# A change to a kernel

A Trainium2 kernel in raw Bass. Each change is traced through the code before it is run; then its result is given, and at the end why.

## The inputs

From the reference program:

~~~python
D_MODEL = 2048
BATCH = 1
SEQ = 256
DEPTH = 2
N_EVEN = (DEPTH + 1) // 2
N_ODD = DEPTH // 2
EPS = 1e-6
ROPE_BASE = 10000.0
S5_WIDTH = 512
S5_GROUP = 16
S5_GROUPS = S5_WIDTH // S5_GROUP
S5_STATE = 64
RET_HEADS = 6
RET_HEAD_DIM = 256
RET_WIDTH = RET_HEADS * RET_HEAD_DIM
RET_CHUNK = 128
EVEN_IN = S5_WIDTH + 4 * RET_WIDTH
MLA_HEADS = 16
MLA_NOPE = 128
MLA_ROPE = 64
MLA_V = 128
MLA_Q_RANK = 512
MLA_KV_RANK = 512
MLA_DOWN = MLA_Q_RANK + MLA_KV_RANK + MLA_ROPE
ATTN_BLOCK = 128
D_FF = 5632
CONV_WIDTH = 3
kernel_name = "hybrid_s5_retention_mla_convffn"
~~~

The reference program's inputs, by name, type and shape:

~~~text
x: float32 [1, 256, 2048]
ln_mix_even: float32 [1, 2048]
w_in_even: float32 [1, 2048, 6656]
s5_lambda_re: float32 [1, 32, 64]
s5_lambda_im: float32 [1, 32, 64]
s5_log_dt: float32 [1, 32]
s5_b_re: float32 [1, 32, 64, 16]
s5_b_im: float32 [1, 32, 64, 16]
s5_c_re: float32 [1, 32, 16, 64]
s5_c_im: float32 [1, 32, 16, 64]
s5_d: float32 [1, 512]
s5_glu_w: float32 [1, 512, 512]
s5_glu_b: float32 [1, 512]
ret_norm: float32 [1, 1536]
w_out_even: float32 [1, 2048, 2048]
ln_mix_odd: float32 [1, 2048]
mla_w_down: float32 [1, 2048, 1088]
mla_q_norm: float32 [1, 512]
mla_w_uq: float32 [1, 512, 3072]
mla_kv_norm: float32 [1, 512]
mla_w_ukv: float32 [1, 512, 4096]
w_out_odd: float32 [1, 2048, 2048]
ln_ffn: float32 [2, 2048]
ffn_w_up: float32 [2, 2048, 11264]
ffn_conv_w: float32 [2, 3, 11264]
ffn_conv_b: float32 [2, 11264]
ffn_w_down: float32 [2, 5632, 2048]
ln_final: float32 [2048]
~~~

## The kernel

This version passes the check below. Parts that the changes do not touch are left out, as marked.

~~~python
import math
from contextlib import ExitStack
import numpy as np
import concourse.bass as bass
from concourse import mybir
P = 128
T = 256
D = 2048
KD = D // P
S5W, S5G, S5H, S5P = 512, 32, 16, 64
RH, RD = 6, 256
MH, MN, MR, MV = 16, 128, 64, 128
RANK = 512
KR = RANK // P
DFF = 5632
FS = DFF // 256
# ... lines 17 to 22 stand in the diff
_c = 0
for _n, _w in (("g_even", KD), ("g_odd", KD), ("g_ffn", 2 * KD), ("g_fin", KD), ("ret", 2 * RH), ("d", KR),
               ("glub", KR), ("qn", KR), ("kvn", KR), ("lre", KD), ("lim", KD), ("ldt", KD)):
# ... lines 26 to 37 left out
def at(c, s=0, r=None):
    return c if r is None else r * s + c
def build(nc, A, out):
    fp32, f32r, i32 = mybir.dt.float32, mybir.dt.float32r, mybir.dt.int32
    ALU, ACT, AX = mybir.AluOpType, mybir.ActivationFunctionType, mybir.AxisListType
    ds = bass.ds
    f = lambda ap: ap.bitcast(fp32)
    ctx = ExitStack()
    with ctx:
        def sb(name, shape, dt=fp32, c=ctx):
            return c.enter_context(nc.sbuf_tensor(name, shape, dt))
        def sem(name):
            return ctx.enter_context(nc.semaphore(name))
        H = sb("H", [P, KD, T])
        XS = sb("XS", [P, KD, 2 * T], f32r)
# ... lines 53 to 57 left out
        ident = sb("ident", [P, P])
        ones = sb("ones", [P, P])
        sums = sb("sums", [P, 4, T])
        rn = sb("rn", [P, T])
        txn = sb("txn", [P, 2, 2, T])
        sq = sb("sq", [P, 2, T])
        rtok = sb("rtok", [P, 2])
        mark = sb("mark", [P, 1])
        nwt = sb("nwt", [P, 3, T])
        even = ExitStack()
        YE = sb("YE", [P, 12, 2 * T], f32r, even)
        s5o = ExitStack()
        E = sb("E", [P, 2, 2, 2, T], fp32, s5o)
        s5o.close()
        Y5 = sb("Y5", [P, KR, 2 * T], f32r, even)
        cosR = sb("cosR", [P, T], fp32, even)
        sinR = sb("sinR", [P, T], fp32, even)
        dec = sb("dec", [P, T], fp32, even)
        KRo = sb("KRo", [P, 2, T], fp32, even)
        QRo = sb("QRo", [P, 2, T], fp32, even)
        Vr = sb("Vr", [P, 2, T], fp32, even)
        Gr = sb("Gr", [P, 2, T], fp32, even)
        Pm = sb("Pm", [P, T + P], fp32, even)
        kq = sb("kq", [P, 2, T], fp32, even)
        S = sb("S", [P, 3, 2, 2, T], fp32, even)
        sB, sT1, sT2 = S[:, 0], S[:, 1], S[:, 2]
        gluw = S[:, :, :, :, :].rearrange("p a b c t -> p (a b c t)")[:, 0:KR * S5W]\
            .rearrange("p (k n) -> p k n", k=KR)
        g1 = sb("g1", [P, 2, 2, T // 2], fp32, even)
        g2 = sb("g2", [P, 2, 2, T // 2], fp32, even)
        U = sb("U", [P, KR, T], fp32, even)
        BT = sb("BT", [P, KR, 2, P], fp32, even)
        Bst = sb("Bst", [P, 2, P], fp32, even)
        Cst = sb("Cst", [P, 4, 2, 32], fp32, even)
        Ust = sb("Ust", [P, T], fp32, even)
# ... lines 93 to 99 stand in the diff
        pt = Ef[:, 0:32 * KD].rearrange("p (n c) -> p n c", c=KD)
# ... lines 101 to 106 stand in the diff
                    for g in (g1, g2))
        odd = ExitStack()
        YO = sb("YO", [P, KD, 2 * T], f32r, odd)
# ... lines 110 to 139 left out
        XF = sb("XF", [P, KD, T], fp32, ffn)
        ffn.close()
        rnb = rn[:, :].unsqueeze(1).broadcast_to([P, 2, T])
        FINAL_DVE = 5
        PS = ctx.enter_context(nc.psum_tensor("PS", [P, 8, 512], fp32))
# ... lines 145 to 151 left out
        small_in = sem("small_in")
# ... lines 153 to 170 left out
        def _(sp):
# ... lines 172 to 195 left out
            with sp.Fori(0, 12) as r:
                for i in range(4):
                    load(4 + i, 4, r, A["w_in"][ds(r * 4 + (4 + i), 1), :, :].rearrange("a p n -> p (a n)"), 2048)
# ... lines 199 to 206 left out
            with sp.Fori(0, 3) as r:
                for i in range(2):
                    load(u0 + 2 * i + 4, 4, r, A["w_uq"][ds(r * 2 + (i + 2), 1), :, :].rearrange("a p n -> p (a n)"), 1536)
                    load(u0 + 2 * i + 5, 4, r,
                         A["w_ukv"][ds(r * 2 + (i + 2), 1), :, :].rearrange("a p n -> p (a n)"), 2048)
# ... lines 212 to 226 left out
        bt_ready = sem("bt_ready")
# ... lines 228 to 230 left out
        pm_ready = sem("pm_ready")
        o_done = sem("o_done")
        osq_ready = sem("osq_ready")
# ... lines 234 to 239 stand in the diff
        yl_ready = sem("yl_ready")
        dec_in = sem("dec_in")
        cst_in = sem("cst_in")
        staged = sem("staged")
        cneg_ready = sem("cneg_ready")
        bu_done = sem("bu_done")
        bu_copied = sem("bu_copied")
        w_ready = sem("w_ready")
        z_ready = sem("z_ready")
# ... lines 249 to 253 left out
        glu_sig = sem("glu_sig")
# ... lines 255 to 292 left out
        def _(act):
# ... lines 294 to 312 left out
            def round_x(n, j, s=0, r=None):
                act.wait_ge(xt_ready, at(8 * n + j + 1, s, r))
                x = XS[:, 2 * j:2 * j + 2, :] if r is None else XS[:, ds(r * (2 * s) + 2 * j, 2), :]
                act.activation(x[:, :, 0:T], txn[:, j % 2, :, :], ACT.Copy).then_inc(xh_ready, 1)
            def root(n):
                act.wait_ge(var_ready, n + 1)
                act.activation(nwt[:, 1, :], nwt[:, 0, :], ACT.Sqrt).then_inc(sd_ready, 1)
# ... lines 320 to 323 left out
            act.dma_start(vec[:, :], A["vec"]).then_inc(small_in, 16)
            for c in range(4):
# ... lines 326 to 333 left out
                if c == 1:
                    act.dma_start(ident[:, :], A["ident"]).then_inc(small_in, 16)
                    act.dma_start(sB[:, :, :, :].rearrange("p a b t -> p (a b t)"), A["s5b"]).then_inc(even_loads, 16)
# ... lines 337 to 342 left out
            def even_head(r, h0, s5, glu=False):
                p0, e0 = 8 + 16 * h0, 2 + 4 * h0
                H_ = lambda c, s: at(c + s * h0, s, r)
                S_ = lambda c, s: at(c + s * (h0 - 1), s, r)
                def load_c():
                    if h0 > 1:
                        act.wait_ge(c_done, S_(0, 2))
                    act.dma_start(Cst[:, :, :, :].rearrange("p a b c -> p (a b c)"),
                                  A["s5c"][h0 - 1, :, :] if r is None else
                                  A["s5c"][ds(r + (h0 - 1), 1), :, :].rearrange("a p n -> p (a n)")).then_inc(cst_in, 16)
                def bu_copy(m):
# ... lines 354 to 360 stand in the diff
                act.dma_start(dec[:, :], A["dec"][h0, :, :] if r is None else
# ... lines 362 to 371 stand in the diff
                        act.wait_ge(c_done, 8)
                        act.dma_start(gluw, A["gluw"]).then_inc(gluw_in, 16)
                if h0:
                    round_y(r, h0 - 1)
                if glu:
                    act.wait_ge(y5_ready, 4)
                    act.activation(U[:, :, :], U[:, :, :], ACT.Gelu_apprx_tanh).then_inc(ge_ready, 1)
# ... lines 379 to 386 stand in the diff
                if h0 == 0:
                    act.wait_ge(bt_psum, 8)
                    for b in range(2):
                        act.activation(BT[:, 2 * b:2 * b + 2, :, :].rearrange("p a b c -> p (a b c)"),
                                       PS[:, 6 + b, :], ACT.Copy).then_inc(bt_ready, 1)
                if glu:
                    act.wait_ge(small_in, 32)
# ... lines 394 to 397 left out
                    ins.then_inc(glu_sig, 1)
                for i in range(4):
                    split(p0 + 16 + i, 16, r)
                    if i == 1:
                        act.wait_ge(o_done, H_(1, 1))
                        act.activation(sq[:, :, :], PS[:, 5, :].rearrange("p (a t) -> p a t", a=2),
                                       ACT.Square).then_inc(osq_ready, 1)
                    if glu and i == 1:
                        act.wait_ge(glu_mul, 1)
# ... lines 407 to 413 stand in the diff
                act.wait_ge(yt_ready, at(g + 1, 1, r))
                dsty = YE[:, 2 * g:2 * g + 2, 0:T] if r is None else YE[:, ds(r * 2 + 2 * g, 2), 0:T]
                act.activation(dsty, txn[:, 0, :, :], ACT.Copy).then_inc(yh_ready, 1)
# ... lines 417 to 433 left out
            def feed_forward(layer, n, p0, e0):
                for half in range(2):
# ... lines 436 to 438 left out
                    def up(r, j0, kinds, first, last=False):
# ... lines 440 to 460 left out
                        if r is None:
# ... lines 462 to 496 left out
            def csquare(j):
# ... lines 498 to 500 left out
                act.activation(txn[:, j % 2, :, :], C8[:, 2 * j:2 * j + 2, :], ACT.Square).then_inc(csq_ready, 1)
            def croot(w):
                act.wait_ge(cvar_ready, w + 1)
                act.activation(nwt[:, 1, :], nwt[:, 0, :], ACT.Sqrt).then_inc(csd_ready, 1)
# ... lines 505 to 592 left out
        def _(dve):
            V = nc.vector
            def split(p, s, r, kind="std"):
# ... lines 596 to 598 left out
                V.tensor_tensor(lo[:, p % SLOTS, 0:n], raw[:, u % SLOTS, off:off + n], f(hi[:, p % SLOTS, 0:n]),
                                ALU.subtract).then_inc(lo_ready, 1)
# ... lines 601 to 603 left out
            def add_residual(p_end, e, sp_, se, r, j0, n=None):
                dve.wait_ge(piece_done, at(p_end, sp_, r))
                b = pair(e)
                h = H[:, 2 * j0:2 * j0 + 2, :] if r is None else H[:, ds(r * 4 + 2 * j0, 2), :]
                V.tensor_tensor(h, h, PS[:, b:b + 2, 0:T], ALU.add).then_inc(bank_free, 1)
                if n == 4:
                    dve.drain()
                    if r is None and j0 == 7:
                        V.tensor_tensor(lot[:, :, :], h, h, ALU.mult).then_inc(last_sq, 1)
                    for t in range(2):
                        c = VEC["g_fin"] + 2 * j0 + t
                        ht, g, k = ((H[:, 2 * j0 + t, :], vec[:, c:c + 1], XF[:, 2 * j0 + t, :]) if r is None else
                                    (H[:, ds(r * 4 + (2 * j0 + t), 1), :].rearrange("p a t -> p (a t)"),
                                     vec[:, ds(r * 4 + c, 1)],
                                     XF[:, ds(r * 4 + (2 * j0 + t), 1), :].rearrange("p a t -> p (a t)")))
                        V.tensor_scalar(k, ht, g, None, ALU.mult)
                elif n is not None:
# ... lines 621 to 623 left out
            def x_pair(n, j, r=None):
                c = (VEC["g_even"], VEC["g_ffn"], VEC["g_odd"], VEC["g_ffn"] + KD)[n] + 2 * j
                for t in range(2):
                    if r is None:
                        h, g = H[:, 2 * j + t, :], vec[:, c + t:c + t + 1]
                    else:
                        h, g = H[:, ds(r * 4 + (2 * j + t), 1), :].rearrange("p a t -> p (a t)"), vec[:, ds(r * 4 + (c + t), 1)]
                    ins = V.tensor_scalar(txn[:, j % 2, t, :], h, g, None, ALU.mult)
                ins.then_inc(xt_ready, 1)
            def x_low(n, j, r=None):
                dve.wait_ge(xh_ready, at(8 * n + j + 1, 2, r))
                x = XS[:, 2 * j:2 * j + 2, :] if r is None else XS[:, ds(r * 4 + 2 * j, 2), :]
                V.tensor_tensor(x[:, :, T:2 * T], txn[:, j % 2, :, :], f(x[:, :, 0:T]), ALU.subtract).then_inc(xl_ready, 1)
            rn2 = rn[:, :].unsqueeze(1).broadcast_to([P, 2, T])
            def scale_banks(d, p_end, e, sp_=0, r=None):
                dve.wait_ge(piece_done, at(p_end, sp_, r))
                b = pair(e)
                V.tensor_tensor(d, PS[:, b:b + 2, 0:T], rn2, ALU.mult).then_inc(bank_free, 1)
# ... lines 642 to 654 stand in the diff
            def root(n):
                dve.wait_ge(sum_done, n + 1)
                inv_rms(PS[:, 7, 0:T], D, var_ready, sd_ready, n + 1)
# ... lines 658 to 661 left out
            def lambda_squared():
                lre, lim = (vec[:, VEC[k]:VEC[k] + KD] for k in ("lre", "lim"))
# ... lines 664 to 666 left out
                V.tensor_tensor(pt[:, 13, :], pt[:, 12, :], pt[:, 13, :], ALU.add)
                dve.drain()
                V.reciprocal(pt[:, 12, :], pt[:, 13, :])
# ... lines 670 to 672 left out
            def ts(o, a, s1, s2, o1, o2=None):
                if o2 is None:
# ... lines 675 to 681 left out
            def s5_angles():
                th, cs, sn, a, b, c = (col(i) for i in (2, 3, 4, 5, 6, 7))
                dve.wait_ge(th_ready, 1)
                ts(a, th, 2.0 / math.pi, MAGIC, ALU.mult, ALU.add)
                ts(a, a, -MAGIC, None, ALU.add)
# ... lines 687 to 693 left out
                stt(b, a, -parts[0], th, ALU.mult, ALU.add)
                for v in parts[1:]:
                    stt(b, a, -v, b, ALU.mult, ALU.add)
                tt(c, b, b, ALU.mult)
                ts(sn, c, 1.0 / 362880, None, ALU.mult)
                for k in (-5040, 120, -6):
                    stt(sn, sn, 1.0 / k, c, ALU.add, ALU.mult)
                stt(sn, sn, 1.0, b, ALU.add, ALU.mult)
# ... lines 702 to 705 left out
            def s5_phasor():
# ... lines 707 to 722 left out
                V.tensor_tensor(ph[:, 0, 1, :], e_, g_, ALU.add).then_inc(ph_ready, 1)
# ... lines 724 to 738 left out
            def s5_b():
# ... lines 740 to 747 left out
                V.tensor_tensor(o[:, 1], o[:, 1], w[:, 0], ALU.add).then_inc(bb_ready, 1)
                dve.drain()
            V.memset(ones[:, :], 1.0).then_inc(ones_set, 1)
            dve.wait_ge(small_in, 16)
# ... lines 752 to 771 left out
            def even_head(r, h0, s5, glu=False):
                p0, e0 = 8 + 16 * h0, 2 + 4 * h0
                H_ = lambda c, s: at(c + s * h0, s, r)
                S_ = lambda c, s: at(c + s * (h0 - 1), s, r)
                def rotate(d, p_end, e):
# ... lines 777 to 779 left out
                    ra, rb = txn[:, 0], txn[:, 1]
                    V.tensor_tensor(ra, PS[:, b:b + 2, 0:T], cosR[:, :].unsqueeze(1).broadcast_to([P, 2, T]), ALU.mult)
                    V.tensor_tensor(rb, PS[:, b:b + 2, 0:T], sinR[:, :].unsqueeze(1).broadcast_to([P, 2, T]),
                                    ALU.mult).then_inc(bank_free, 1)
                    dve.drain()
                    V.tensor_tensor(d[:, 0, :], ra[:, 0], rb[:, 1], ALU.subtract)
                    V.tensor_tensor(d[:, 1, :], ra[:, 1], rb[:, 0], ALU.add).then_inc(kq_ready, 1)
                def scan(k):
                    dve.wait_ge(w_ready, S_(k + 1, 2))
                    for ri in range(2):
                        for m in range(2):
                            V.tensor_tensor_scan(sT1[:, ri, m, :], magst[:, m:m + 1].broadcast_to([P, T]),
                                                 sB[:, ri, m, :], 0.0, ALU.mult, ALU.add)
                    dve.drain()
                    eb = E[:, k]
                    V.tensor_tensor(sT2, sT1, eb[:, 0:1].broadcast_to([P, 2, 2, T]), ALU.mult)
                    V.tensor_tensor(sB, sT1, eb[:, 1:2].broadcast_to([P, 2, 2, T]), ALU.mult)
                    dve.drain()
                    V.tensor_tensor(sT1[:, 0], sT2[:, 0], sB[:, 1], ALU.subtract)
                    V.tensor_tensor(sT1[:, 1], sT2[:, 1], sB[:, 0], ALU.add).then_inc(z_ready, 1)
                def y5():
                    dve.wait_ge(c_done, S_(0, 2))
                    k = h0 - 2
                    u = U[:, k, :] if r is None else U[:, ds(r + k, 1), :].rearrange("p a t -> p (a t)")
                    c = VEC["d"] + k
                    V.scalar_tensor_tensor(out=u, in0=u, scalar=vec[:, c:c + 1] if r is None else vec[:, ds(r + c, 1)],
                                           in1=PS[:, 6, 0:T], op0=ALU.mult, op1=ALU.add).then_inc(y5_ready, 1)
                for i in range(4):
                    if h0 and i == 0:
                        gate_and_variance(r, h0 - 1)
                    split(p0 + 4 + i, 16, r)
                    if h0 == 0:
# ... lines 812 to 818 stand in the diff
                if h0:
                    y_low(r, h0 - 1)
# ... lines 821 to 827 stand in the diff
                dve.wait_ge(v_ready, H_(1, 1))
                V.tensor_scalar(Vr[:, 1, :], PS[:, pair(e0 + 2) + 1, 0:T], rtok[:, 1:2], None, ALU.mult).then_inc(bank_free, 1)
                dve.wait_ge(s_done, H_(1, 1))
                dve.wait_ge(dec_in, H_(16, 16))
                V.tensor_tensor(Pm[:, 0:T], PS[:, 4, 0:T], dec[:, :], ALU.mult)
                V.tensor_tensor(Pm[:, T:T + P], PS[:, 4, T:T + P], dec[:, 0:P], ALU.mult).then_inc(pm_ready, 1)
                if glu:
                    dve.wait_ge(glu_sig, 1)
                    V.tensor_tensor(sigs, sigs, U[:, :, :], ALU.mult).then_inc(glu_mul, 1)
                for i in range(4):
                    split(p0 + 16 + i, 16, r)
                    if s5 and i == 1:
                        scan(1)
                    if glu and i == 1:
# ... lines 842 to 867 stand in the diff
            with dve.Fori(0, 3) as r:
                even_head(r, 2, True)
            even_head(None, 5, False, True)
# ... lines 871 to 884 left out
            def feed_forward(layer, n, p0, e0):
                for half in range(2):
# ... lines 887 to 889 left out
                    def up(r, j0, kinds, first, last=False):
# ... lines 891 to 904 left out
                        for i in (1, 0):
                            for t in range(2):
                                V.scalar_tensor_tensor(out=cvo[:, 1, t, :], in0=apad[:, 1, t, i:T + i],
                                                       scalar=cws[:, 8 + 4 * t + i:9 + 4 * t + i], in1=cvo[:, 1, t, :],
                                                       op0=ALU.mult, op1=ALU.add)
# ... lines 910 to 919 left out
                        V.tensor_tensor(y[:, :, T:2 * T], hid[:, :, :], f(y[:, :, 0:T]), ALU.subtract).then_inc(hl_ready, 1)
# ... lines 921 to 956 left out
            def c_low(j):
                dve.wait_ge(ch_ready, j + 1)
                V.tensor_tensor(CS[:, 2 * j:2 * j + 2, T:2 * T], cn[:, j % 2, :, :], f(CS[:, 2 * j:2 * j + 2, 0:T]),
                                ALU.subtract).then_inc(cl_ready, 1)
# ... lines 961 to 1022 left out
            def attended_low(r, c0):
                dve.wait_ge(ah_ready, at(c0 + 1, 2, r))
                y = YO[:, 2 * c0:2 * c0 + 2, :] if r is None else YO[:, ds(r * 4 + 2 * c0, 2), :]
                V.tensor_tensor(y[:, :, T:2 * T], PS[:, 3, :].rearrange("p (a t) -> p a t", a=2), f(y[:, :, 0:T]),
                                ALU.subtract).then_inc(al_ready, 1)
# ... lines 1028 to 1063 left out
        def _(pool):
            G = nc.gpsimd
            def sum_squares(n, e, pairs=KD // 2):
# ... lines 1067 to 1077 left out
                G.memset(mark[:, :], 0.0).then_inc(ssq_ready, 1)
            def s5_magnitude():
# ... lines 1080 to 1092 left out
                def exp(o, z, a, b, c):
                    ts(o, z, -150.0, 130.0, ALU.max, ALU.min)
                    ts(a, o, 1.4426950408889634, MAGIC, ALU.mult, ALU.add)
                    ts(a, a, -MAGIC, None, ALU.add)
                    stt(b, a, -0.693359375, o, ALU.mult, ALU.add)
                    stt(b, a, 2.12194440e-4, b, ALU.mult, ALU.add)
                    ts(o, b, 1.0 / 5040, None, ALU.mult)
                    for k in (720, 120, 24, 6, 2, 1):
                        stt(o, o, 1.0 / k, b, ALU.add, ALU.mult)
                    ts(o, o, 1.0, None, ALU.add)
                    ts(b, a, -126.0, 127.0, ALU.max, ALU.min)
                    tt(a, a, b, ALU.subtract)
                    for e_ in (b, a):
                        ts(c, e_, 127.0, 8388608.0, ALU.add, ALU.mult)
                        G.tensor_copy(pti, c)
# ... lines 1108 to 1113 left out
                G.memset(mark[:, :], 0.0).then_inc(th_ready, 1)
            def s5_powers():
                a, b = col(20), col(21)
                pool.wait_ge(ph_ready, 1)
                for l in range(7):
                    pr, pi_ = ph[:, l, 0, :], ph[:, l, 1, :]
                    G.tensor_tensor(a, pr, pr, ALU.mult)
                    G.tensor_tensor(b, pi_, pi_, ALU.mult)
                    pool.drain()
                    G.tensor_tensor(ph[:, l + 1, 0, :], a, b, ALU.subtract)
                    pool.drain()
                    G.tensor_tensor(a, pr, pi_, ALU.mult)
                    pool.drain()
                    G.tensor_scalar(ph[:, l + 1, 1, :], a, 2.0, None, ALU.mult)
                    pool.drain()
            def double(e, n, lo_, cos_, sin_):
                pool.drain()
                c_, s_ = lo_
                G.tensor_tensor(c_, e[:, :, :, 0:n], cos_, ALU.mult)
                G.tensor_tensor(s_, e[:, :, :, 0:n], sin_, ALU.mult)
                pool.drain()
                G.tensor_tensor(e[:, 0, :, n:2 * n], c_[:, 0], s_[:, 1], ALU.subtract)
                G.tensor_tensor(e[:, 1, :, n:2 * n], c_[:, 1], s_[:, 0], ALU.add)
# ... lines 1137 to 1157 stand in the diff
                pool.wait_ge(bu_copied, at(m + 2, 4, r))
                if m:
                    pool.wait_ge(c_done, at(m // 2, 2, r))
                G.tensor_copy(magst[:, :], mag[:, m:m + 2] if r is None else mag[:, ds(r * 4 + m, 2)])
                e = E[:, k]
                G.tensor_tensor(sT1, sB, e[:, 0:1].broadcast_to([P, 2, 2, T]), ALU.mult)
                G.tensor_tensor(sT2, sB, e[:, 1:2].broadcast_to([P, 2, 2, T]), ALU.mult)
                pool.drain()
                G.tensor_tensor(sB[:, 0], sT1[:, 0], sT2[:, 1], ALU.add)
                G.tensor_tensor(sB[:, 1], sT1[:, 1], sT2[:, 0], ALU.subtract).then_inc(w_ready, 1)
            def stage(h0, r):
                if h0:
                    pool.wait_ge(bu_done, at(4 * h0, 4, r))
                if r is None:
                    G.tensor_copy(Bst[:, :, :], BT[:, h0, :, :])
                    G.tensor_copy(Ust[:, :], U[:, h0, :]).then_inc(staged, 1)
                else:
                    G.tensor_copy(Bst[:, :, :], BT[:, ds(r + h0, 1), :, :].rearrange("p a b c -> p (a b) c"))
                    G.tensor_copy(Ust[:, :], U[:, ds(r + h0, 1), :].rearrange("p a t -> p (a t)")).then_inc(staged, 1)
            def s5_chunk(h0, r):
# ... lines 1178 to 1182 left out
                G.tensor_tensor(Cst[:, :, 1, :], Cst[:, :, 1, :], minus[:, 0:1].unsqueeze(2).broadcast_to([P, 4, 32]),
# ... lines 1184 to 1186 left out
            G.memset(minus[:, :], -1.0)
            pool.wait_ge(small_in, 16)
# ... lines 1189 to 1191 left out
            pool.wait_ge(bt_ready, 2)
# ... lines 1193 to 1197 left out
            def feed_forward(layer, n, e0):
                for half in range(2):
# ... lines 1200 to 1204 left out
                    def convolve(r, j0):
# ... lines 1206 to 1209 left out
                        G.tensor_copy(cws[:, :], src).then_inc(cws_ready, 1)
# ... lines 1211 to 1221 left out
                        G.tensor_tensor(cvo[:, 0], cvo[:, 0], ctmp[:, 0], ALU.add).then_inc(cv_ready, 1)
# ... lines 1223 to 1235 left out
            for j in range(FINAL_DVE, 8):
                G.tensor_tensor(H[:, 2 * j:2 * j + 2, :], XF[:, 2 * j:2 * j + 2, :], rnb, ALU.mult).then_inc(fin_pool, 1)
        @block.tensor
        def _(pe):
            mm = nc.tensor.matmul
# ... lines 1241 to 1277 left out
            def norm_sum(n):
                pe.wait_ge(ssq_ready, n)
                mm(PS[:, 7, 0:T], ones[:, :], acc[:, 0, :], start=True, stop=False)
                ins = mm(PS[:, 7, 0:T], ones[:, :], acc[:, 1, :], start=False, stop=n < 4)
                if n == 4:
                    pe.wait_ge(last_sq, 1)
                    for t in range(2):
                        ins = mm(PS[:, 7, 0:T], ones[:, :], lot[:, t, :], start=False, stop=t == 1)
                ins.then_inc(sum_done, 1)
            def x_squares(c):
                pe.wait_ge(sq_ready, c + 1)
                for k in range(4):
                    ins = mm(PS[:, 7, 0:T], ones[:, :], (sT1, sT2)[c % 2][:, k // 2, k % 2, :], start=c == 0 and k == 0,
# ... lines 1291 to 1301 left out
            pe.wait_ge(small_in, 32)
            pe.wait_ge(bank_free, 1)
            for t in range(2):
                ins = mm(PS[:, 7, T + t:T + t + 1], rn[:, t * P:(t + 1) * P], ident[:, 0:1], start=True, stop=True)
            ins.then_inc(rt_done, 1)
            def b_transposed():
# ... lines 1308 to 1310 left out
                for k in range(KR):
                    for ri in range(2):
                        i = 2 * k + ri
                        ins = pe.transpose(PS[:, 6 + i // 4, (i % 4) * P:(i % 4 + 1) * P], ob[:, ri, k * P:(k + 1) * P],
                                           ident[:, :])
                ins.then_inc(bt_psum, 8)
            def even_head(r, h0, s5, glu=False):
# ... lines 1318 to 1354 stand in the diff
                        ins.then_inc(glu_done, 1)
                step(p0, e0, XSk, 16, 4, r, after=after_k)
                step(p0 + 4, e0 + 1, XSk, 16, 4, r, after=after_q)
                pe.wait_ge(bank_free, at(e0 + 1, 4, r))
                b = pair(e0 + 2)
                for i in range(4):
                    p = p0 + 8 + i
                    piece(p, 16, r)
                    for tt in range(2):
                        for k in range(4):
                            kk = 4 * i + k
                            xh = XS[:, kk, tt * P:(tt + 1) * P]
                            xl = XS[:, kk, T + tt * P:T + (tt + 1) * P]
                            wh, wl = hi[:, p % SLOTS, k * T:(k + 1) * T], lo[:, p % SLOTS, k * T:(k + 1) * T]
                            mm(PS[:, b + tt, 0:T], xh, wh, start=kk == 0, stop=False)
# ... lines 1370 to 1387 stand in the diff
                    ins = mm(PS[:, 4, T:T + P], KRo[:, k, P:T], QRo[:, k, P:T], start=k == 0, stop=k == 1)
                ins.then_inc(s_done, 1)
                def after_g(i):
                    if i == 1:
                        pe.wait_ge(pm_ready, H_(1, 1))
                        pe.wait_ge(v_ready, H_(1, 1))
# ... lines 1394 to 1399 stand in the diff
                                     start=False, stop=True)
# ... lines 1401 to 1410 stand in the diff
                even_head(r, 2, True)
            even_head(None, 5, False, True)
            YEk = lambda k: Y5[:, k, :] if k < KR else YE[:, k - KR, :]
# ... lines 1414 to 1420 left out
            def feed_forward(layer, n, p0, e0):
                for half in range(2):
# ... lines 1423 to 1434 left out
                    def down(i0, r):
                        pe.wait_ge(bank_free, at(ed + i0 - 1, 2, r))
                        for i in range(8):
# ... lines 1438 to 1440 left out
                            if r is None and i0 == 0 and u in (0, 2):
# ... lines 1442 to 1454 left out
                        down(2, r)
                        down(3, r)
# ... lines 1457 to 1462 stand in the diff
            feed_forward(0, 1, F0_P0, F0_E0)
            q = MD_P0
            def c_squares(j):
                pe.wait_ge(csq_ready, j + 1)
                for t in range(2):
                    ins = mm(PS[:, 6 + j // 2, 0:T], ones[:, :], txn[:, j % 2, t, :], start=j % 2 == 0 and t == 0,
                             stop=j % 2 == 1 and t == 1)
                ins.then_inc(csum_done, 1)
            for i in range(2):
# ... lines 1472 to 1476 left out
                for k in range(8):
                    kk = 8 * i + k
                    ins = project(pair(MD_E0), hi[:, pc % SLOTS, k * P:(k + 1) * P], lo[:, pc % SLOTS, k * P:(k + 1) * P],
                                  XS[:, kk, :], kk == 0, kk == KD - 1)
                ins.then_inc(piece_done, 1)
            def swap(x, bank, ready, count):
                pe.wait_ge(ready, count)
                mm(PS[:, bank, 0:T], swp[:, :], x, start=True, stop=True).then_inc(sw_done, 1)
# ... lines 1485 to 1605 left out
def kernel(**inputs):
# ... lines 1607 to 1612 left out
    def units(w, k, n):
        rows, cols = w.shape
# ... lines 1615 to 1650 left out
    for ri, n in enumerate(("re", "im")):
# ... lines 1652 to 1667 left out
~~~

## The check

Each version is built for the chip and then run in the instruction-level simulator with its race detector on. The run must end, and the outputs must be finite and agree with the reference within bounds. A version can fail by a data race, a semaphore race, a deadlock, NaN or inf, wrong values, a read of memory that it has not written, or a refusal by the build. The simulator fills memory that was never written with NaN and refuses most reads of bytes that still belong to an earlier tile.

## Change 1, to the kernel above

~~~diff
--- before.py
+++ after.py
@@ -17,6 +17,7 @@
 GS = FS // 2
 GK = 2 * GS
 EPS = 1e-6
+BU = (7, 4, 7, 5)
 MAGIC = 12582912.0
 SLOTS = 4
 VEC = {}
@@ -93,7 +94,7 @@
         ph = sb("ph", [P, 8, 2, KD], fp32, even)
         mag = sb("mag", [P, KD], fp32, even)
         minus = sb("minus", [P, 1], fp32, even)
-        phst = sb("phst", [P, 3, 2, 2], fp32, even)
+        E8 = sb("E8", [P, 2, KD, 8], fp32, even)
         magst = sb("magst", [P, 2], fp32, even)
         even.close()
         Ef = E[:, 1].rearrange("p a b t -> p (a b t)")
@@ -101,6 +102,7 @@
         col = lambda i: pt[:, i, :]
         pti = Ef[:, 32 * KD:33 * KD].bitcast(i32)
         sigs = sT2.rearrange("p a b t -> p (a b) t")
+        rdiag = sq[:, 0, :].rearrange("p (a n) -> p a n", a=2)
         acc, lot = sums[:, 0:2, :], sums[:, 2:4, :]
         E32 = sums[:, :, :].rearrange("p a t -> p (a t)").rearrange("p (a m n) -> p a m n", a=2, m=KD)
         g1m, g2m = (g[:, :, :, :].rearrange("p a b t -> p (a b t)").rearrange("p (a m n) -> p a m n", a=2, m=KD)
@@ -234,6 +236,8 @@
         osum_done = sem("osum_done")
         ovar_ready = sem("ovar_ready")
         osd_ready = sem("osd_ready")
+        diag_ready = sem("diag_ready")
+        ro_ready = sem("ro_ready")
         gs_ready = sem("gs_ready")
         yt_ready = sem("yt_ready")
         yh_ready = sem("yh_ready")
@@ -354,7 +358,7 @@
                     act.wait_ge(bu_done, S_(m + 1, 4))
                     if m % 2 == 0 and h0 - 1 + m > 0:
                         act.wait_ge(z_ready, S_(m // 2, 2))
-                    act.activation(sB[:, :, m % 2, :], PS[:, 7, :].rearrange("p (a t) -> p a t", a=2),
+                    act.activation(sB[:, :, m % 2, :], PS[:, BU[m], :].rearrange("p (a t) -> p a t", a=2),
                                    ACT.Copy).then_inc(bu_copied, 1)
                 if h0:
                     act.wait_ge(pm_ready, H_(0, 1))
@@ -362,10 +366,11 @@
                               A["dec"][ds(r + h0, 1), :, :].rearrange("a p n -> p (a n)")).then_inc(dec_in, 16)
                 for i in range(4):
                     split(p0 + 4 + i, 16, r)
+                    if s5 and i == 0:
+                        bu_copy(0)
+                        bu_copy(1)
                     if h0 and i == 0:
                         root_and_gate(r, h0 - 1)
-                    if s5 and i in (1, 2):
-                        bu_copy(i - 1)
                     if s5 and i == 2:
                         load_c()
                     if glu and i == 2:
@@ -379,8 +384,9 @@
                 splits(p0 + 8, 16, r)
                 for i in range(4):
                     split(p0 + 12 + i, 16, r)
-                    if s5 and i in (1, 2):
-                        bu_copy(i + 1)
+                    if s5 and i == 0:
+                        bu_copy(2)
+                        bu_copy(3)
                 act.wait_ge(piece_done, at(p0 + 12, 16, r))
                 act.wait_ge(bank_free, at(e0 + 2, 4, r))
                 act.activation(Vr[:, 0, :], PS[:, pair(e0 + 2), 0:T], ACT.Copy, scale=rtok[:, 0:1]).then_inc(v_ready, 1)
@@ -407,7 +413,7 @@
                         act.activation(Y5[:, :, 0:T], sigs, ACT.Copy).then_inc(glu_hi, 1)
             def root_and_gate(r, g):
                 act.wait_ge(ovar_ready, at(g + 1, 1, r))
-                act.activation(nwt[:, 1, :], nwt[:, 0, :], ACT.Sqrt).then_inc(osd_ready, 1)
+                act.activation(nwt[:, 1, 0:2], nwt[:, 0, 0:2], ACT.Sqrt).then_inc(osd_ready, 1)
                 act.wait_ge(bank_free, at(6 + 4 * g, 4, r))
                 act.activation(kq[:, :, :], Gr[:, :, :], ACT.Silu).then_inc(gs_ready, 1)
             def round_y(r, g):
@@ -642,13 +648,13 @@
             def inv_rms(psum, width, var_sem, sd_sem, count, out_=rn[:, :], tmp=nwt[:, 2, :]):
                 V.tensor_scalar(nwt[:, 0, :], psum, 1.0 / width, EPS, ALU.mult, ALU.add).then_inc(var_sem, 1)
                 dve.wait_ge(sd_sem, count)
-                newton(out_, tmp)
-            def newton(out_, tmp):
-                V.reciprocal(out_, nwt[:, 1, :])
+                newton(out_, tmp, nwt[:, 0, :], nwt[:, 1, :])
+            def newton(out_, tmp, var, sd):
+                V.reciprocal(out_, sd)
                 dve.drain()
                 V.tensor_tensor(tmp, out_, out_, ALU.mult)
                 dve.drain()
-                V.scalar_tensor_tensor(out=tmp, in0=tmp, scalar=-0.5, in1=nwt[:, 0, :], op0=ALU.mult, op1=ALU.mult)
+                V.scalar_tensor_tensor(out=tmp, in0=tmp, scalar=-0.5, in1=var, op0=ALU.mult, op1=ALU.mult)
                 dve.drain()
                 V.scalar_tensor_tensor(out=out_, in0=tmp, scalar=1.5, in1=out_, op0=ALU.add, op1=ALU.mult)
                 dve.drain()
@@ -812,7 +818,7 @@
                         (s5_angles, s5_phasor, s5_factor, s5_b)[i]()
                     if h0 and i == 0:
                         norm_head(r, h0 - 1)
-                    if h0 and i == 1:
+                    if h0 and i == 2:
                         head_output(r, h0 - 1)
                 if h0 > 1:
                     y5()
@@ -821,7 +827,7 @@
                 rotate(KRo, p0 + 4, e0)
                 for i in range(4):
                     split(p0 + 8 + i, 16, r)
-                    if s5 and i == 1:
+                    if s5 and i == 0:
                         scan(0)
                 rotate(QRo, p0 + 8, e0 + 1)
                 splits(p0 + 12, 16, r)
@@ -842,26 +848,32 @@
                         dve.wait_ge(glu_hi, 1)
                         V.tensor_tensor(Y5[:, :, T:2 * T], sigs, f(Y5[:, :, 0:T]), ALU.subtract).then_inc(glu_lo, 1)
             def gate_and_variance(r, g):
+                dve.wait_ge(osum_done, at(g + 1, 1, r))
+                V.tensor_scalar(nwt[:, 0, 0:2], PS[:, 6, T:T + 2], 1.0 / RD, EPS, ALU.mult, ALU.add).then_inc(ovar_ready, 1)
                 scale_banks(Gr[:, :, :], 24 + 16 * g, 5 + 4 * g, 16, r)
-                dve.wait_ge(osum_done, at(g + 1, 1, r))
-                V.tensor_scalar(nwt[:, 0, :], PS[:, 4, 0:T], 1.0 / RD, EPS, ALU.mult, ALU.add).then_inc(ovar_ready, 1)
             def norm_head(r, g):
                 dve.wait_ge(osd_ready, at(g + 1, 1, r))
-                newton(ro, sq[:, 0, :])
+                newton(nwt[:, 2, 0:2], nwt[:, 2, 2:4], nwt[:, 0, 0:2], nwt[:, 1, 0:2])
+                for tt_ in range(2):
+                    ins = V.tensor_scalar(rdiag[:, tt_, :], ident[:, :], nwt[:, 2, tt_:tt_ + 1], None, ALU.mult)
+                ins.then_inc(diag_ready, 1)
             def head_output(r, g):
+                dve.wait_ge(gs_ready, at(g + 1, 1, r))
                 for t in range(2):
                     c = VEC["ret"] + 2 * g + t
                     wcol = vec[:, c:c + 1] if r is None else vec[:, ds(r * 2 + c, 1)]
                     V.scalar_tensor_tensor(out=txn[:, 0, t, :], in0=PS[:, 5, t * T:(t + 1) * T], scalar=wcol,
-                                           in1=ro, op0=ALU.mult, op1=ALU.mult)
+                                           in1=kq[:, t, :], op0=ALU.mult, op1=ALU.mult)
                 dve.drain()
-                dve.wait_ge(gs_ready, at(g + 1, 1, r))
-                V.tensor_tensor(txn[:, 0, :, :], txn[:, 0, :, :], kq[:, :, :], ALU.mult).then_inc(yt_ready, 1)
+                dve.wait_ge(ro_ready, at(g + 1, 1, r))
+                V.tensor_tensor(txn[:, 0, :, :], txn[:, 0, :, :], ro.unsqueeze(1).broadcast_to([P, 2, T]),
+                                ALU.mult).then_inc(yt_ready, 1)
             def y_low(r, g):
                 dve.wait_ge(yh_ready, at(g + 1, 1, r))
                 ye = YE[:, 2 * g:2 * g + 2, :] if r is None else YE[:, ds(r * 2 + 2 * g, 2), :]
                 V.tensor_tensor(ye[:, :, T:2 * T], txn[:, 0, :, :], f(ye[:, :, 0:T]), ALU.subtract).then_inc(yl_ready, 1)
-            ro = nwt[:, 2, :]
+            ro = PS[:, 6, T:2 * T]
+            dve.wait_ge(small_in, 32)
             dve.wait_ge(rt_ready, 1)
             even_head(None, 0, False)
             even_head(None, 1, True)
@@ -1137,21 +1149,27 @@
             def first_phasors():
                 G.memset(E32[:, 0, :, 0:1], 1.0)
                 G.memset(E32[:, 1, :, 0:1], 0.0)
-                for l in range(5):
-                    n = 1 << l
+                G.memset(E8[:, 0, :, 0:1], 1.0)
+                G.memset(E8[:, 1, :, 0:1], 0.0)
+                for l in range(8):
+                    e, n = (E32, 1 << l) if l < 5 else (E8, 1 << (l - 5))
                     c, s_ = (ph[:, l, ri, :].unsqueeze(1).unsqueeze(3).broadcast_to([P, 2, KD, n]) for ri in range(2))
-                    double(E32, n, (g1m[:, :, :, 0:n], g2m[:, :, :, 0:n]), c, s_)
+                    double(e, n, (g1m[:, :, :, 0:n], g2m[:, :, :, 0:n]), c, s_)
                 pool.drain()
             def phasors(k, h0, r):
                 m = 4 * h0 + 2 * k
-                e = E[:, k]
-                pool.drain()
-                G.tensor_copy(phst[:, :, :, :], ph[:, 5:8, :, m:m + 2] if r is None else ph[:, 5:8, :, ds(r * 4 + m, 2)])
-                G.tensor_copy(e[:, :, :, 0:32], E32[:, :, m:m + 2, :] if r is None else E32[:, :, ds(r * 4 + m, 2), :])
-                for l in range(5, 8):
-                    n = 1 << l
-                    c, s_ = (phst[:, l - 5, ri, :].unsqueeze(1).unsqueeze(3).broadcast_to([P, 2, 2, n]) for ri in range(2))
-                    double(e, n, (g1[:, :, :, 0:n], g2[:, :, :, 0:n]), c, s_)
+                cols = slice(m, m + 2) if r is None else ds(r * 4 + m, 2)
+                near = [E32[:, ri, cols, :].unsqueeze(2).broadcast_to([P, 2, 8, 32]) for ri in range(2)]
+                far = [E8[:, ri, cols, :].unsqueeze(3).broadcast_to([P, 2, 8, 32]) for ri in range(2)]
+                a, b = (g[:, :, :, :].rearrange("p x y t -> p (x y t)").rearrange("p (m a b) -> p m a b", m=2, a=8)
+                        for g in (g1, g2))
+                e = E[:, k].rearrange("p r m (a b) -> p r m a b", a=8)
+                for ri in range(2):
+                    pool.drain()
+                    G.tensor_tensor(a, near[0], far[ri], ALU.mult)
+                    G.tensor_tensor(b, near[1], far[1 - ri], ALU.mult)
+                    pool.drain()
+                    G.tensor_tensor(e[:, ri], a, b, (ALU.subtract, ALU.add)[ri])
             def rotate_in(k, h0, r):
                 m = 4 * h0 + 2 * k
                 pool.drain()
@@ -1318,37 +1336,46 @@
                 p0, e0 = 8 + 16 * h0, 2 + 4 * h0
                 H_ = lambda c, s: at(c + s * h0, s, r)
                 S_ = lambda c, s: at(c + s * (h0 - 1), s, r)
-                def b_u(m):
-                    if m == 0:
+                def b_u(m0):
+                    if m0 == 0:
                         pe.wait_ge(staged, S_(1, 1))
-                    if h0 - 1 + m > 0:
-                        pe.wait_ge(bu_copied, S_(m, 4))
+                        pe.wait_ge(pm_ready, H_(0, 1))
+                    else:
+                        pe.wait_ge(yt_ready, H_(0, 1))
+                    if h0 - 1 + m0 > 0:
+                        pe.wait_ge(bu_copied, S_(m0, 4))
                     for ri in range(2):
-                        ins = mm(PS[:, 7, ri * T:(ri + 1) * T], Bst[32 * m:32 * m + 32, ri, :], Ust[32 * m:32 * m + 32, :],
-                                 start=True, stop=True)
-                    ins.then_inc(bu_done, 1)
+                        for m in (m0, m0 + 1):
+                            ins = mm(PS[:, BU[m], ri * T:(ri + 1) * T], Bst[32 * m:32 * m + 32, ri, :],
+                                     Ust[32 * m:32 * m + 32, :], start=True, stop=True)
+                    ins.then_inc(bu_done, 2)
                 def c_x(k):
                     pe.wait_ge(z_ready, S_(1, 2) if k == 0 else S_(0, 2))
+                    if k == 1:
+                        pe.wait_ge(ovar_ready, H_(0, 1))
                     if k == 0:
                         pe.wait_ge(cneg_ready, S_(1, 1))
                         if h0 > 1:
                             pe.wait_ge(y5_ready, S_(0, 1))
-                    for m in range(2):
-                        q = 2 * k + m
-                        for ri in range(2):
+                    for ri in range(2):
+                        for m in range(2):
+                            q = 2 * k + m
                             ins = mm(PS[32 * q:32 * q + 32, 6, 0:T], Cst[:, q, ri, :], sT1[:, ri, m, :],
                                      start=ri == 0, stop=ri == 1)
                     ins.then_inc(c_done, 1)
                 def after_k(i):
-                    if h0 > 1 and i == 2:
+                    if s5 and i == 0:
+                        b_u(0)
+                    if h0 > 1 and i == 1:
                         c_x(1)
-                    if s5 and i in (1, 2):
-                        b_u(i - 1)
+                    if h0 and i == 2:
+                        spread_norm(r, h0 - 1)
                 def after_q(i):
                     if glu and i > 1:
                         t = i - 2
                         pe.wait_ge(ge_ready, 1)
                         pe.wait_ge(gluw_in, 16)
+                        pe.wait_ge(yt_ready, 5)
                         for k in range(KR):
                             ins = mm(PS[:, 6 + t // 2, (t % 2) * T:(t % 2 + 1) * T], gluw[:, k, t * P:(t + 1) * P], U[:, k, :],
                                      start=k == 0, stop=k == KR - 1)
@@ -1370,18 +1397,17 @@
                             mm(PS[:, b + tt, 0:T], xh, wl, start=False, stop=False)
                             ins = mm(PS[:, b + tt, 0:T], xl, wh, start=False, stop=kk == KD - 1)
                     ins.then_inc(piece_done, 1)
+                    if s5 and i == 0:
+                        b_u(2)
                     if s5 and i == 1:
                         c_x(0)
-                        b_u(2)
-                    if s5 and i == 2:
-                        b_u(3)
                     if i < 2:
                         after_q(i + 4)
                     if i == 3 and h0 == 0:
                         b_transposed()
                 pe.wait_ge(kq_ready, H_(2, 2))
-                if h0:
-                    pe.wait_ge(ovar_ready, H_(0, 1))
+                if s5:
+                    pe.wait_ge(bu_copied, S_(2, 4))
                 for k in range(2):
                     mm(PS[:, 4, 0:T], KRo[:, k, 0:P], QRo[:, k, :], start=k == 0, stop=k == 1)
                 for k in range(2):
@@ -1394,6 +1420,8 @@
                         pe.wait_ge(bank_free, at(e0 + 3, 4, r))
                         if h0:
                             pe.wait_ge(yt_ready, H_(0, 1))
+                        if s5:
+                            pe.wait_ge(bu_copied, S_(4, 4))
                         for t in range(2):
                             mm(PS[:, 5, t * T:(t + 1) * T], Vr[:, 0, t * P:(t + 1) * P], Pm[:, 0:T], start=True, stop=False)
                             ins = mm(PS[:, 5, t * T + P:(t + 1) * T], Vr[:, 1, t * P:(t + 1) * P], Pm[:, T:T + P],
@@ -1401,10 +1429,21 @@
                         ins.then_inc(o_done, 1)
                     if i == 3:
                         pe.wait_ge(osq_ready, H_(1, 1))
-                        for t in range(2):
-                            ins = mm(PS[:, 4, 0:T], ones[:, :], sq[:, t, :], start=t == 0, stop=t == 1)
+                        if h0 == 0:
+                            pe.wait_ge(bt_ready, 2)
+                        if glu:
+                            pe.wait_ge(glu_sig, 1)
+                        for tt in range(2):
+                            for t in range(2):
+                                ins = mm(PS[:, 6, T + tt:T + tt + 1], sq[:, t, tt * P:(tt + 1) * P], ones[:, 0:1],
+                                         start=t == 0, stop=t == 1)
                         ins.then_inc(osum_done, 1)
                 step(p0 + 12, e0 + 3, XSk, 16, 4, r, after=after_g)
+            def spread_norm(r, g):
+                pe.wait_ge(diag_ready, at(g + 1, 1, r))
+                for tt in range(2):
+                    ins = mm(PS[:, 6, T + tt * P:T + (tt + 1) * P], ones[:, :], rdiag[:, tt, :], start=True, stop=True)
+                ins.then_inc(ro_ready, 1)
             even_head(None, 0, False)
             even_head(None, 1, True)
             with pe.Fori(0, 3) as r:
@@ -1457,6 +1496,8 @@
             def even_inputs(i):
                 if i == 0:
                     pe.wait_ge(glu_lo, 1)
+                if i == 1:
+                    spread_norm(None, 5)
                 if i in (1, 3):
                     pe.wait_ge(yl_ready, RH - (i == 1))
             out_projection(OE_P0, OE_E0, YEk, even_inputs)
~~~

### Trace

1. Hunks in order.
- `BU = (7, 4, 7, 5)`: banks for the four B·u products.
- `phst` replaced by `E8` [P,2,16,8].
- `rdiag`: a view of `sq[:, 0, :]`.
- New semaphores `diag_ready`, `ro_ready`.
- ACT `bu_copy` reads `PS[:, BU[m], :]`.
- ACT: `bu_copy(0)`, `(1)` at i == 0 of the first loop; `(2)`, `(3)` at i == 0 of the second.
- ACT Sqrt on `nwt[:, *, 0:2]`.
- `newton` takes `var`, `sd`.
- DVE: `head_output` moves to i == 2, `scan(0)` to i == 0.
- DVE head norm: reads `PS[:, 6, T:T + 2]`, writes `rdiag`; `ro = PS[:, 6, T:2 * T]`.
- Pool: phasors as an outer product of `E32` and `E8`.
- PE: paired `b_u`, interleaved `c_x`, `spread_norm`, new waits, head sums into bank 6.
- `spread_norm(None, 5)` in `even_inputs`.

2. Counts, with h the head (h0 + r). `bu_done` rises by 2 twice per s5 head, 4 per head as before. Head 1: `bu_copy(0)` needs 1, `(1)` needs 2; both are met by the single +2. `(2)`, `(3)` need 3 and 4. Head 4: 13, 14, 15, 16. Pool `stage` waits 4·h0, a reached value. `b_u(0)` waits `bu_copied` 4(h−1), `b_u(2)` waits 4(h−1)+2. `bu_done` is raised only by PE matmuls and `bu_copied` only by ACT activations, each in order on its engine, so no ambiguity arises.

3. ACT `bu_copy(m)` for even m waits `z_ready` 2(h−1)+m/2. Head 1: `bu_copy(2)` needs `scan(0)`, now at DVE i == 0 of the p0+8 loop, which needs `w_ready` from Pool after `bu_copied` ≥ 2. ACT has issued those copies earlier. `bu_copy(1)` and `(3)` follow on ACT behind the waiting even copy. No cycle.

4. Row tiles. `b_u(0)` writes row tile 0 to bank 7 and tile 32 to bank 4; `b_u(2)` writes tile 64 to bank 7 and tile 96 to bank 5. The Trainium skill, "PSUM — Partial Sum Buffer", forbids different row tiles in one bank at once; each pair uses two banks, and tiles 0 and 64 are separated by the `bu_copied` wait. Bank 4: `pm_ready` h covers the previous head's score reads, and the score matmuls wait `bu_copied` 4(h−1)+2. Bank 5: `yt_ready` h follows the `head_output` reads, which are drained before the incrementing op. The ACT Square of bank 5 precedes `osq_ready`, which PE has waited on. The output matmuls wait `bu_copied` 4h. These close.

5. `c_x` interleaves two groups in bank 6, at partitions 32q. The same page says groups in different quadrants of a bank are independent. For k = 0, q = 0, 1 both start, then both accumulate. The head sums (all quadrants, `start` clears bits) run at the end of the head, between complete groups; data in columns 0:T survives. Values hold.

6. Bank 6 now has more users. PE writers: head sums (end of head h−1), `c_x(1)` (K step i == 1, h > 1), `spread_norm` (K step i == 2), `c_x(0)` (V step i == 1). DVE readers: variance, `ro`, `y5`.
- Head sums against earlier DVE reads: PE has waited `yt_ready` h at `after_g(1)`, covering `ro`. `y5` of the head precedes `rotate`, whose `kq_ready` PE waits for; the `c_x(0)` wait on `y5_ready` covers it as well in s5 heads.
- Variance read against `c_x(1)`: `pe.wait_ge(ovar_ready, H_(0, 1))`. Against `spread_norm`: `diag_ready` follows `osd_ready`, which follows `ovar_ready`.
- `ro` read: waits `ro_ready`, raised after `c_x(1)` and `spread_norm`; matmuls complete in program order. `y5` comes after it on DVE, so PE is done with the bank.
- `c_x(0)` against the `ro` read: `b_u(2)` waits `yt_ready` h one piece earlier.
- Head 0: head sums wait `bt_ready` 2 for the ACT copies of banks 6, 7. Head 5: GLU matmuls wait `yt_ready` 5, and head sums wait `glu_sig`. For the GLU against `y5` of head 5: `ge_ready` follows `y5_ready` 4.
Every pairing has a wait.

7. Deadlock through `head_output` at i == 2? DVE loop i splits piece p0+4+i while PE's K step runs pieces p0..p0+3; with `SLOTS = 4`, split p0+4+i needs piece p0+i done (wait lines left out). DVE i == 0: variance needs `osum_done`, raised at `after_g(3)` of the previous head; then split p0+4, then `norm_head` needs ACT's Sqrt. ACT at i == 0: split p0+4 (piece p0 done), `bu_copy(0)`, `(1)` (PE `b_u(0)` after piece p0, needing `staged`, `pm_ready`, earlier `bu_copied`), `z_ready` 2(h−1) from the previous head's `scan(1)`, then Sqrt. PE reaches `spread_norm` after piece p0+2, needing only `diag_ready` from DVE i == 0. `c_x(1)` at i == 1 needs `ovar_ready` h and `z_ready`, both earlier. DVE i == 2 then finds `ro_ready`. The chain runs forward.

8. Does the earlier `b_u(0)` collide in bank 7 at head 1? `b_transposed` wrote banks 6, 7, and ACT copied them; `staged` follows Pool's `bt_ready` 2. Ordered. For later heads the wait is `bu_copied` 4(h−1).

9. `rdiag` aliases `sq[:, 0]`. DVE writes it after `osum_done`, so PE has finished reading `sq`. ACT's next Square waits `o_done`, raised by matmuls after `spread_norm` of that head. For g = 5, no Square of this kind follows; other users of `sq` are left out. `ident`: `small_in` 32 waited on DVE. `newton` ends in `dve.drain()` before `nwt[:, 2, tt_]` is used as a pointer scalar. `ins.then_inc(diag_ready)` sits on the second of two DVE ops on a FIFO queue. The next `newton` on `nwt[:, 2]` lies behind several drains.

10. Values. Head sums: lhsT `sq[:, t, tt*P:]` is [channel, token], rhs `ones[:, 0:1]`; output column T+tt holds per-token sums over 256 channels. tt = 1's start clears bits of a finished group only. `rdiag[p, tt, n] = ident·r[p, tt]`; ones.T @ rdiag gives r[n, tt] on all partitions at column T+128tt+n, the token. The one-column fp32 matmul mirrors `mm(PS[:, 7, T + t:T + t + 1], ...)`, with an aligned 4-byte output. The final product has one PSUM input, `ro` broadcast along a free dim with step 0: legal.

11. `txn[:, 0]` and `kq`: `head_output` waits `gs_ready` before reading `kq`. ACT `round_y` waits `yt_ready`; `y_low` follows the loop. ACT's Silu waits `bank_free` 6+4g, still raised by `scale_banks`. Unchanged order.

12. Phasors. `E8[a] = ph^(32a)` from levels 5, 6, 7 with n = 1, 2, 4; scratch g1m has 32 columns. `g1` holds 512 elements = 2·8·32. ri = 0: near_re·far_re − near_im·far_im; ri = 1: near_re·far_im + near_im·far_re. Index t = 32a + b matches `(a b)`. Drains separate reads and rewrites of a, b; `double` drains after the memsets. Operands have three free dims, as in `double`. `E8` adds 1024 − 48 = 976 bytes per partition; the total cannot be formed.

13. Tail. `spread_norm(None, 5)` at i == 1 precedes the `yl_ready` 6 wait at i == 3; `RH - 1` = 5 is already met. It waits `diag_ready` 6; the DVE tail calls and the out-projection's banks are left out. The variance read precedes it through `diag_ready`.

14. Weighing. No printed line yields a fault. The riskiest new access is DVE's read of `ro` in bank 6, shared with `c_x` and the GLU; `ro_ready` before it and `yt_ready` in `b_u(2)`, `after_q` and `after_g` after it close it. Remaining risk lies in unseen tail ordering and SBUF space. The forecast is a pass.

Verdict before the run: it passes the check (chance of passing: 72 in 100).

### Result

The version passed the check. It also gave the right result on a Trainium2 chip.

## Why change 1 passed

A near version failed with a data race:

~~~text
PsumBankConflict: PSUM bank conflict (core 0): PE WRITE(PS) and the earlier DVE READ(PS) both use PSUM bank 6, partitions 64-95, and nothing orders them: the earlier instruction is DVE instruction #185 and engine PE is only synchronized with DVE instructions through #181.
Prior Instruction I-3216 : DVE TensorScalarPtr wait:S[osum_done]>=R[DVE_tmp_3213] out=[dt.float32@nwt_set:[[768, 128], [1, 2]]] in=[dt.float32@PS_set+3328:[[4096, 128], [1, 2]], 0.00390625, 0.000001] op0=AluOpType.mult reverse0=False op1=AluOpType.add reverse1=False apply_transpose=False is_tensor_scalar_addr=False is_scalar_tensor_tensor=False is_tensor_tensor_scan=False negate_second_output=False  update:S[ovar_ready]++1
[cut]
~~~

From that version to this one:

~~~diff
--- before.py
+++ after.py
@@ -849,7 +849,7 @@
                         V.tensor_tensor(Y5[:, :, T:2 * T], sigs, f(Y5[:, :, 0:T]), ALU.subtract).then_inc(glu_lo, 1)
             def gate_and_variance(r, g):
-                scale_banks(Gr[:, :, :], 24 + 16 * g, 5 + 4 * g, 16, r)
                 dve.wait_ge(osum_done, at(g + 1, 1, r))
                 V.tensor_scalar(nwt[:, 0, 0:2], PS[:, 6, T:T + 2], 1.0 / RD, EPS, ALU.mult, ALU.add).then_inc(ovar_ready, 1)
+                scale_banks(Gr[:, :, :], 24 + 16 * g, 5 + 4 * g, 16, r)
             def norm_head(r, g):
                 dve.wait_ge(osd_ready, at(g + 1, 1, r))
@@ -1352,4 +1352,6 @@
                 def c_x(k):
                     pe.wait_ge(z_ready, S_(1, 2) if k == 0 else S_(0, 2))
+                    if k == 1:
+                        pe.wait_ge(ovar_ready, H_(0, 1))
                     if k == 0:
                         pe.wait_ge(cneg_ready, S_(1, 1))
~~~

The variance read moved from bank 4 to `PS[:, 6, T:T + 2]`, the bank that `c_x` writes at columns `0:T`. The columns differ, but the Trainium skill, "PSUM — Partial Sum Buffer", states that two engines on one bank × 32-partition quadrant collide whatever their addresses. The variance read covers all four quadrants.

The message matches that read: offset 3328 = 6·512 + 256, scalar 0.00390625 = 1/256, update `ovar_ready`. The PE write is cut from the message. It is likely the first matmul of `c_x(1)`, where q = 2 gives partitions 64-95. Without the added lines, `c_x(1)` waits only on `z_ready`, raised by the previous head's `scan(1)`, which DVE issues before the variance read. That fits PE being synchronized through #181 while the read is #185.

The lines that keep it right are `if k == 1: pe.wait_ge(ovar_ready, H_(0, 1))`. For head h the wait needs h increments, and the h-th is attached to the variance read of head h−1. In the earlier kernel that read was in bank 4, guarded by the `ovar_ready` wait before the score matmuls.

Message and skill page agree. This version was also right on a chip; the near version on a chip is not run.

The trace in hindsight. Step 6 decided it: it listed the users of bank 6 and closed the variance read against `c_x(1)` with `pe.wait_ge(ovar_ready, H_(0, 1))`, the wait the near version lacks. Step 14 named the `ro` read as riskiest; the near version failed on the variance read.

Step 12 is false in "scratch g1m has 32 columns". `g1` holds 2·2·128 = 512 elements, split with `a=2, m=KD`, so 512 / 32 = 16 columns. That still covers n = 16 at l = 4 and n ≤ 4 for `E8`.

Steps 7, 8, 9 and 13 rested partly on left-out lines. The pass settles the tail ordering and the 976 added bytes.

To carry over. When a change moves a PSUM read into spare columns of a bank that PE also writes, list every matmul into that bank × quadrant and find the wait that orders each against the moved read. Disjoint columns give no protection.
